# A change to a kernel

A Trainium2 kernel in raw Bass. Each change is traced through the code before it is run; then its result is given, and at the end why.

## The inputs

From the reference program:

~~~python
D_MODEL = 1024
BATCH = 1
SEQ = 256
DEPTH = 2
HEAD_DIM = 64
N_MEM = 256
MEM_HEADS = 4
CROSS_WIDTH = MEM_HEADS * HEAD_DIM
MIX_WIDTH = 12 * HEAD_DIM
ATTN_WIDTH = MIX_WIDTH + CROSS_WIDTH
EPS = 1e-6
NEG = -1e30
MLA_HEADS = 12
MLA_Q_RANK = 384
MLA_KV_RANK = 256
MLA_NOPE = 64
MLA_ROPE = 32
MLA_V = 64
MLA_QK = MLA_NOPE + MLA_ROPE
ROPE_THETA = 10000.0
Q_BLOCK = 128
MLA_IN = MLA_Q_RANK + MLA_KV_RANK + MLA_ROPE + CROSS_WIDTH
SWA_Q_HEADS = 12
SWA_KV_HEADS = 4
SWA_GROUP = SWA_Q_HEADS // SWA_KV_HEADS
WINDOW = 128
SWA_IN = (SWA_Q_HEADS + 2 * SWA_KV_HEADS) * HEAD_DIM + CROSS_WIDTH
D_FF = 4 * D_MODEL
N_MLA_LAYERS = (DEPTH + 1) // 2
N_SWA_LAYERS = DEPTH // 2
CHUNK = 64
CONV_WIDTH = D_MODEL // 2
LRU_WIDTH = D_MODEL // 2
CONV_GROUPS = CONV_WIDTH // HEAD_DIM
LRU_HEADS = LRU_WIDTH // HEAD_DIM
SHORT_CONV_K = 3
LRU_CONV_K = 4
RG_C = 8.0
SB_HEADS = D_MODEL // HEAD_DIM
D_FF_2 = ((8 * D_MODEL // 3 + 255) // 256) * 256
N_MOD = 6
def setup_inputs(seed=0):
    out = dict(first_inputs(seed))
    for name, value in second_inputs(seed + 1).items():
        if name != "x":
            out[name + "_2"] = value
    return out
def setup_inputs(seed=0):
    import zlib
    import numpy as np
    out = dict(_drawn_inputs(seed))
    spreads = {}
    factors = {'attn_norm_g': 6.198,
     'mem_norm_g': 8.0,
     'mla_q_norm_g': 8.0,
     'mla_kv_norm_g': 8.0,
     'swa_sinks': 14.894,
     'l0_mix_norm_2': 4.887,
     'l0_conv_b_b_2': 45.053,
     'l0_rg_a_b_2': 64.0,
     'l0_rg_x_b_2': 64.0,
     'l0_ffn_norm_2': 26.592,
     'l1_mix_norm_2': 149.292,
     'l1_q_norm_2': 200.0,
     'l1_k_norm_2': 200.0,
     'l1_ffn_norm_2': 37.253}
    for name, (base, spread) in spreads.items():
        noise = np.random.default_rng([zlib.crc32(name.encode()), seed]).standard_normal(out[name].shape)
        drawn = base * np.exp(spread * noise) if base else spread * noise
        out[name] = __import__('jax').numpy.asarray(drawn.astype(out[name].dtype))
    for name, factor in factors.items():
        out[name] = (out[name] * factor).astype(out[name].dtype)
    return out
~~~

## The kernel

This version passes the check below. Parts that the changes do not touch are left out, as marked.

~~~python
from contextlib import ExitStack
import math
import concourse.bass as bass
from concourse import mybir
F32 = mybir.dt.float32
F32R = mybir.dt.float32r
I32 = mybir.dt.int32
ALU = mybir.AluOpType
ACT = mybir.ActivationFunctionType
AX = mybir.AxisListType
P = 128
T = 256
NT = T // P
D = 1024
KD = D // P
# ... lines 16 to 19 left out
MLA_HEADS, QR, KVR, ROPE = 12, 384, 256, 32
# ... lines 21 to 25 left out
FF = 4 * D
GB = 256
SLOT = KD * BANK
# ... lines 29 to 41 left out
SHAPES = {"w_uq": (3, MLA_HEADS * QK), "w_ukv": (2, MLA_HEADS * 2 * HD), "swa": (KD, 384),
          "ffn_down0": (11, 256), "ffn_down1": (11, 256)}
SHAPE = [SHAPES.get(name, (KD, BANK)) for name, slots, _, _ in STREAM for _ in range(slots)]
SHAPE[FIRST_SLOT["w_in"] + 1] = (KD, QR + KVR + ROPE + CROSS - BANK)
# ... lines 46 to 52 left out
NORMS = [("mem", KD), ("attn0", KD), ("qn", 3), ("kvn", 2), ("mlp0", KD), ("attn1", KD), ("mlp1", KD),
         ("final", KD), ("mix0", KD), ("ffn0", KD), ("mix1", KD), ("ffn1", KD)]
MODULATED = {"mix0": (0, 0), "ffn0": (0, 1), "mix1": (1, 0), "ffn1": (1, 1)}
NORM_AT = {name: k for k, (name, _) in enumerate(NORMS)}
def squares(c):
    return 4 if c == KD else 1
def pieces(c):
    if c == KD:
        return [[0], [1], [2, 3], [4, 5], [6, 7]]
    return [list(range(a, min(a + 2, c))) for a in range(0, c, 2)]
NORM_SQ = [sum(squares(c) for name, c in NORMS[:k] if name != "mix0") for k in range(len(NORMS) + 1)]
SPLIT_NORMS = [c if name != "final" else 0 for name, c in NORMS]
NORM_PIECES = [sum(len(pieces(c)) for c in SPLIT_NORMS[:k]) for k in range(len(NORMS) + 1)]
ADA_GROUP = {"w_o0": 0, "up0": 1, "down0": 5, "swa": 9, "w_o1": 10, "up1": 11, "down1": 15, "gate_up0": 19}
HIDDEN_BEFORE = {"0": 0, "1": 16, "ffn0": 32, "ffn1": 43}
HEADS = [("mla", 0, h) for h in range(MLA_HEADS)] + [("cross", 0, h) for h in range(MEM_HEADS)] \
# ... lines 69 to 74 stand in the diff
    return hc % (MLA_HEADS + MEM_HEADS) % 3
def build(nc, a, out):
    ctx = ExitStack()
    with ctx:
        def sb(name, shape, dt=F32):
            return ctx.enter_context(nc.sbuf_tensor(name, shape, dt))
        def sem(name):
            return ctx.enter_context(nc.semaphore(name))
        raw = sb("raw", [P, 2, SLOT])
        w_hi = sb("w_hi", [P, 2, SLOT], F32R)
        w_lo = sb("w_lo", [P, 2, SLOT], F32R)
        ada_raw = sb("ada_raw", [P, 2, 2, BANK])
        xT = sb("xT", [P, KD, T])
        h_hi = sb("h_hi", [P, KD, T], F32R)
        gained_sq = nc.alloc_sbuf_tensor_at("gained_sq", [P, KD, T], F32, offset=nc.sbuf_base - 4 * KD * T)
        h_lo = sb("h_lo", [P, KD, T], F32R)
        h_full = nc.alloc_sbuf_tensor_at("h_full", [P, KD, T], F32, offset=nc.sbuf_base - 4 * KD * T)
# ... lines 92 to 99 left out
        modg = sb("modg", [P, 2, 2, KD])
# ... lines 101 to 110 left out
        silu_c = sb("silu_c", [P, KD])
# ... lines 112 to 116 left out
        def at(name, first, shape, dt=F32):
            return nc.alloc_sbuf_tensor_at(name, shape, dt, offset=arena_at + 4 * first)
        rows_mem = at("rows_mem", 3648, [P, NT, D])
        rows_x = at("rows_x", 5952, [P, NT, D])
        memT = at("memT", 8256, [P, KD, T])
        sq = at("sq", 10304, [P, KD, T])
# ... lines 123 to 139 left out
        sq_c = at("sq_c", 9792, [P, 3, T])
        cq_hi = at("cq_hi", 10560, [P, 3, T], F32R)
        cq_lo = at("cq_lo", 11328, [P, 3, T], F32R)
        ckv_hi = at("ckv_hi", 12096, [P, 2, T], F32R)
        ckv_lo = at("ckv_lo", 12608, [P, 2, T], F32R)
        cqT = at("cqT", 13120, [P, 3, T])
        ckvT = at("ckvT", 13888, [P, 2, T])
        rope_tmp = at("rope_tmp", 9792, [P, 4, NT, MLA_HEADS, HALF])
# ... lines 148 to 155 stand in the diff
        swa_v = at("swa_v", 2048, [P, NT, 4 * HD])
        qx1 = at("qx1", 2560, [P, 2, T])
        probs1 = at("probs1", 3072, [P, 3, BANK])
        probsT1 = at("probsT1", 8192, [P, 3, BANK])
        dist = at("dist", 4608, [P, 3 * P])
        alibi = at("alibi", 4992, [P, 2, 384])
        swa_kT_swapped = at("swa_kT_swapped", 12352, [P, 2, T])
        o_rows1 = at("o_rows1", 5760, [P, NT, D])
# ... lines 164 to 177 left out
        sb_qT = at("sb_qT", 6144, [P, KD, T])
        sb_kT = at("sb_kT", 8192, [P, KD, T])
# ... lines 180 to 186 left out
        ps = ctx.enter_context(nc.psum_tensor("ps", [P, 8, BANK], F32))
        NORM_BANK, ADA_BANK = 6, 7
        GAINED_BANK = 5
        SCORE_BANKS, TURNED_BANKS = (2, 3, 0), (4, 5, 1)
        vec_loaded, mem_loaded, x_loaded, pos_loaded = sem("vec_loaded"), sem("mem_loaded"), sem("x_loaded"), sem("pos_loaded")
        rg_loaded = sem("rg_loaded")
        raw_loaded = [sem("raw_loaded0"), sem("raw_loaded1")]
        split_hi, split_lo = sem("split_hi"), sem("split_lo")
# ... lines 195 to 200 stand in the diff
        vec_cols, resid_ready = sem("vec_cols"), sem("resid_ready")
        norm_sq, norm_sum, norm_total = sem("norm_sq"), sem("norm_sum"), sem("norm_total")
        gained = sem("gained")
        norm_var, norm_y, norm_h, norm_hi, norm_lo = (sem("norm_var"), sem("norm_y"), sem("norm_h"),
                                                      sem("norm_hi"), sem("norm_lo"))
        lam_log, decay_rates, gqk_ready, dist_ready = sem("lam_log"), sem("decay_rates"), sem("gqk_ready"), sem("dist_ready")
        angles, sines, rope_done = sem("angles"), sem("sines"), sem("rope_done")
        scores, biased, exped, probs_turned, probs_copied, heads_done, o_copied = (
            sem("scores"), sem("biased"), sem("exped"), sem("probs_turned"), sem("probs_copied"),
            sem("heads_done"), sem("o_copied"))
        alibi_ready, sink_arg, sink_exp = sem("alibi_ready"), sem("sink_arg"), sem("sink_exp")
        mix_turned, mix_full, mix_hi, mix_lo = sem("mix_turned"), sem("mix_full"), sem("mix_hi"), sem("mix_lo")
        hid_sq, hid_hi, hid_lo = sem("hid_sq"), sem("hid_hi"), sem("hid_lo")
        xr_ready, gates, gates_out, decay, tanh_done, gain_sq, gain = (
            sem("xr_ready"), sem("gates"), sem("gates_out"), sem("decay"), sem("tanh_done"), sem("gain_sq"), sem("gain"))
        qk_sq, qk_var, qk_y, qk_scaled, qk_turned, qk_out = (
            sem("qk_sq"), sem("qk_var"), sem("qk_y"), sem("qk_scaled"), sem("qk_turned"), sem("qk_out"))
        z_ready, z_soft, sp_ready, sp_masked, u_ready, sums_ready, logw_ready, w_exped, w_masked = (
            sem("z_ready"), sem("z_soft"), sem("sp_ready"), sem("sp_masked"), sem("u_ready"), sem("sums_ready"),
            sem("logw_ready"), sem("w_exped"), sem("w_masked"))
        q_out, k_out, qk_banks = sem("q_out"), sem("k_out"), sem("qk_banks")
        out_copied, stored = [sem("out_copied0"), sem("out_copied1")], sem("stored")
# ... lines 223 to 228 left out
        def ring(buf, slot, kc, cols):
            return buf[:, slot, 0:kc * cols].rearrange("p (c n) -> p c n", c=kc)
        class Slot:
            def __init__(self, phase, j, i=None, step=0):
                n = FIRST_SLOT[phase] + j
                grow = (lambda per, first: first) if i is None else (lambda per, first: i * (step * per) + first)
                self.slot = n % 2
                self.first = n < 2
                self.kc, self.cols = SHAPE[n]
                self.words = self.kc * self.cols
# ... lines 239 to 243 left out
        def turn(phase, j, i=None, step=0):
            return FIRST_TURN[phase] + j if i is None else i * step + (FIRST_TURN[phase] + j)
# ... lines 246 to 258 left out
        for key, name in (("rga_b", "l0_rg_a_b_2"), ("rgx_b", "l0_rg_x_b_2")):
            load_rows(rows_a, a[name].rearrange("(c two) j -> c (two j)", two=2), COL_A[key])
# ... lines 261 to 264 left out
        for key, name in (("gq", "l1_q_norm_2"), ("gk", "l1_k_norm_2")):
            for half in range(2):
                vector_loads.append((rows_b[COL_B[key]:COL_B[key] + 1, half * HD:(half + 1) * HD],
                                     a[name].rearrange("(o d) -> o d", o=1)))
        @block.sync
        def _(sp):
            def load(s, src):
                if not s.first:
                    sp.wait_ge(split_lo, s.free)
                kc = s.kc
                to, cut = ring(raw, s.slot, kc, s.cols), kc // 2
                sp.dma_start(to[:, 0:cut, :], src[:, 0:cut, :]).then_inc(raw_loaded[s.slot], 16)
                sp.dma_start(to[:, cut:kc, :], src[:, cut:kc, :]).then_inc(raw_loaded[s.slot], 16)
# ... lines 278 to 291 left out
            def load_columns(phase, w, slots, order=None):
                for j in range(slots):
                    at_block = order[j] if order else j
                    load(Slot(phase, j), k_major(w)[:, :, at_block * BANK:(at_block + 1) * BANK])
            def load_mlp(l):
# ... lines 297 to 300 left out
                with sp.Fori(0, 2) as i:
                    for j in range(4):
                        load(Slot(f"down{l}", j, i, 4), w_down[:, j * KD:(j + 1) * KD, bass.ds(i * BANK, BANK)])
            def load_ffn(l):
                gate, up, down = (k_major(a[f"l{l}_ffn_w_{x}_2"]) for x in ("gate", "up", "down"))
                def load_pair(s, first):
                    both = ring(raw, s.slot, KD, 2 * GB)
                    sp.wait_ge(split_lo, s.free)
                    sp.dma_start(both[:, :, 0:GB], gate[:, :, bass.ds(first, GB)]).then_inc(raw_loaded[s.slot], 16)
                    sp.dma_start(both[:, :, GB:2 * GB], up[:, :, bass.ds(first, GB)]).then_inc(raw_loaded[s.slot], 16)
# ... lines 311 to 314 left out
                with sp.Fori(0, 4) as i:
                    for j in range(2):
                        load(Slot(f"ffn_down{l}", j, i, 2), down[:, j * 11:(j + 1) * 11, bass.ds(i * 256, 256)])
            load_columns("w_o0", a["w_o"][0], 2)
# ... lines 319 to 321 left out
            load_columns("w_o1", a["w_o"][1], 2)
# ... lines 323 to 335 left out
        def _(pool):
# ... lines 337 to 349 left out
            for f in range(HALF):
                last = nc.gpsimd.memset(inv_freq[:, f:f + 1], float(10000.0 ** (-(f * 2.0) / ROPE)))
            last.then_inc(consts, 1)
            ada = [k_major(a[f"l{l}_ada_w_2"]) for l in range(2)]
            def ada_load(l, slot, group, quarter, m):
                if not (isinstance(m, int) and m < 2):
                    pool.wait_ge(ada_step, m * 2 - 2)
                pool.dma_start(ada_raw[:, slot, :, :], ada[l][:, 2 * quarter:2 * quarter + 2, group])\
                    .then_inc(ada_loaded[slot], 16)
            def ada_loads(first, last):
                cut = 12 * (first // 12)
                with pool.Fori(first, last) as g:
# ... lines 362 to 364 left out
            def ada_pair(group, half):
                for u in range(2):
                    at_group = slice(group % 12 * BANK, (group % 12 + 1) * BANK)
                    ada_load(group // 12, u, at_group, 2 * half + u, 4 * group + 2 * half + u)
# ... lines 369 to 383 left out
            pool.wait_ge(parts_done, parts_through(FIRST_SLOT["lru_in"] - 1))
            step(nc.gpsimd.memset(rg_w[:, :, :, :], 0.0), 8)
            for g, w in enumerate((a["l0_rg_a_w_2"], a["l0_rg_x_w_2"])):
                for half in range(2):
                    pool.dma_start(rg_w[half * HD:(half + 1) * HD, g, :, half * HD:(half + 1) * HD],
                                   w.rearrange("(b two) i j -> two i b j", two=2)[half]).then_inc(rg_loaded, 16)
            ada_loads(19, 23)
            ada_pair(23, 1)
            pool.wait_ge(parts_done, parts_through(FIRST_SLOT["qkv"] - 1))
# ... lines 393 to 399 left out
            mask = strict[:, :].unsqueeze(1).to_broadcast([P, 2, P])
# ... lines 401 to 415 left out
        def wait_pair(eng, name, q):
# ... lines 417 to 420 left out
            elif name == "mix1":
                for b in range(2):
                    eng.wait_ge(acc_out[b], turn("ffn_down0", q) + 1)
            elif name in ("qn", "kvn"):
                wait_source(eng, name)
            else:
                phase = {"mlp0": "w_o0", "attn1": "down0", "mlp1": "w_o1", "final": "down1", "ffn0": "lru_out",
                         "ffn1": "sb_out"}[name]
                eng.wait_ge(acc_out[q % 2], turn(phase, q // 2) + 1)
        def wait_source(eng, name):
# ... lines 431 to 434 left out
            else:
                last = {"qn": turn("w_in", 0), "kvn": turn("w_in", 1), "mlp0": turn("w_o0", 1), "attn1": turn("down0", 1),
                        "mlp1": turn("w_o1", 1), "final": turn("down1", 1), "ffn0": turn("lru_out", 1),
                        "mix1": turn("ffn_down0", 3), "ffn1": turn("sb_out", 1), "out": turn("ffn_down1", 3)}[name]
                eng.wait_ge(acc_out[0], last + 1)
                eng.wait_ge(acc_out[1], last + 1)
# ... lines 441 to 449 left out
        def _(act):
            steps = [0]
            def link(ins):
                steps[0] += 1
                ins.then_inc(act_step, 1)
                act.wait_ge(act_step, steps[0])
            def split(s, halves=(0, 1)):
                act.wait_ge(raw_loaded[s.slot], s.loaded)
                if not s.first:
                    act.wait_ge(parts_done, s.used)
                for half in halves:
                    cut = slice(half * s.words // 2, (half + 1) * s.words // 2)
                    nc.scalar.activation(w_hi[:, s.slot, cut], raw[:, s.slot, cut], ACT.Copy).then_inc(split_hi, 1)
            def norm(name, used=None, before_parts=None, meanwhile=None):
# ... lines 464 to 485 left out
                if used is not None:
                    before_parts()
                    act.wait_ge(parts_done, used)
# ... lines 489 to 499 left out
            def acc(b, cols=BANK):
                return ps[:, b, 0:cols]
            def wait_part(s, b):
                act.wait_ge(parts_done, wait_count(s, b))
# ... lines 504 to 525 left out
            nc.scalar.activation(silu_c[:, :], col_a[:, COL_A["c"]:COL_A["c"] + KD], ACT.Silu).then_inc(sines, 1)
# ... lines 527 to 535 left out
            for g in range(3):
                act.wait_ge(parts_done, Slot("w_uq", 0).before + 2 * g + 1)
# ... lines 538 to 541 left out
            for g in range(3):
                act.wait_ge(parts_done, Slot("w_ukv", 0).before + 2 * g + 1)
# ... lines 544 to 579 left out
            def heads(first, last):
                for hc in range(first, last + 1):
                    if hc < last:
# ... lines 583 to 596 left out
            def mlp(l):
                norm(f"mlp{l}")
                split(Slot(f"up{l}", 1))
                for j in range(8):
                    s = Slot(f"up{l}", j)
                    for b in range(2):
# ... lines 603 to 606 left out
                        act.wait_ge(acc_out[b], turn(f"up{l}", j) + 1)
                        nc.scalar.activation(full, full, ACT.Square).then_inc(hid_sq, 1)
                        act.wait_ge(hid_sq, 16 * l + 2 * j + b + 1)
                        nc.scalar.activation(a_hi[:, at_pair, :], full, ACT.Copy).then_inc(hid_hi, 1)
                    split(Slot(f"up{l}", j + 2))
                for j in range(7):
                    split(Slot(f"down{l}", j + 2))
# ... lines 614 to 616 left out
            for j in range(4):
                wait_part(Slot("swa", j), 0)
                two = acc(0).rearrange("p (c t) -> p c t", c=2)
                if j < 2:
                    nc.scalar.activation(swa_qT[:, 3 * j:3 * j + 2, :], two, ACT.Copy, scale=-HD ** -0.5).then_inc(acc_out[0], 1)
                elif j == 2:
                    nc.scalar.activation(swa_kT_swapped[0:HD, :, :], two[HD:P], ACT.Copy)
                    nc.scalar.activation(swa_kT_swapped[HD:P, :, :], two[0:HD], ACT.Copy)
                    nc.scalar.activation(swa_kT[:, :, :], two, ACT.Copy).then_inc(acc_out[0], 1)
                else:
                    nc.scalar.activation(qx1[:, :, :], two, ACT.Copy, scale=-HD ** -0.5).then_inc(acc_out[0], 1)
# ... lines 628 to 664 left out
            act.wait_ge(parts_done, parts_through(FIRST_SLOT["lru_in"] + 4))
            for n, q in enumerate(LRU_PAIRS):
                if q < 2:
                    act.wait_ge(acc_out[q], turn("lru_in", 4) + 1)
# ... lines 669 to 674 left out
            def ffn(l):
# ... lines 676 to 678 left out
                for j in range(11):
# ... lines 680 to 682 left out
                    act.wait_ge(acc_out[1], turn(f"gate_up{l}", j) + 1)
                    nc.scalar.activation(a_hi[:, at_pair, :], a_full[:, at_pair, :], ACT.Copy).then_inc(hid_hi, 1)
# ... lines 685 to 694 left out
            def qk_rows(j):
                part, half = j // 2, j % 2
                for b in range(2):
# ... lines 698 to 701 left out
                    nc.scalar.activation(sb_rows[:, part, b, half * BANK:(half + 1) * BANK], acc(b), ACT.Copy).then_inc(acc_out[b], 1)
                    if part < 2:
                        if j >= 1:
                            act.wait_ge(qk_var, j)
                        act.wait_ge(acc_out[b], turn("qkv", j) + 1)
                        nc.scalar.activation(sb_sq[:, b, :], sb_rows[:, part, b, half * BANK:(half + 1) * BANK], ACT.Square).then_inc(qk_sq, 1)
# ... lines 708 to 750 left out
        def _(dve):
            steps = [0]
            def link(ins):
                steps[0] += 1
                ins.then_inc(dve_step, 1)
                dve.wait_ge(dve_step, steps[0])
            def split(s, halves=(0, 1)):
                for half in halves:
                    cut = slice(half * s.words // 2, (half + 1) * s.words // 2)
                    dve.wait_ge(split_hi, s.split + (half + 1))
                    nc.vector.tensor_tensor(w_lo[:, s.slot, cut], raw[:, s.slot, cut], w_hi[:, s.slot, cut].bitcast(F32),
# ... lines 762 to 771 left out
            def norm(name, used=None, summed=False, before_low=None, meanwhile=None):
# ... lines 773 to 776 left out
                if c == KD:
# ... lines 778 to 791 left out
                if name in gains:
                    cols, key, first = gains[name]
                    gain_of = lambda ch: cols[:, COL_A[key] + first + ch:COL_A[key] + first + ch + 1]
# ... lines 795 to 808 left out
                for q, chunks in enumerate(pieces(c)):
# ... lines 810 to 812 left out
                    if used is not None and q == 1:
                        before_low()
                        dve.wait_ge(parts_done, used)
# ... lines 816 to 822 left out
            def final_and_mix0():
# ... lines 824 to 845 left out
                def low(q):
                    dve.wait_ge(norm_hi, NORM_PIECES[k2] + q + 1)
                    for ch in pieces(KD)[q]:
# ... lines 849 to 854 left out
                for q, chunks in enumerate(pieces(KD)):
# ... lines 856 to 863 left out
                low(len(pieces(KD)) - 1)
            def wait_part(s, b):
                dve.wait_ge(parts_done, wait_count(s, b))
            def two(bank):
                return ps[:, bank, :].rearrange("p (c t) -> p c t", c=2)
            def sum_before(following, j, b):
                if (j, b) == (1, 0) and following:
                    sum_squares(following)
            def add_to_residual(phase, j, following=None):
                for b in range(2):
# ... lines 874 to 880 stand in the diff
                    wait_part(Slot(phase, j), b)
                    for ch in range(2):
                        x = xT[:, 4 * j + 2 * b + ch, :]
                        g = 16 + 4 * j + 2 * b + ch
                        ins = nc.vector.scalar_tensor_tensor(x, ps[:, b, ch * T:(ch + 1) * T], mod[:, l, g:g + 1], x,
                                                             ALU.mult, ALU.add)
                    ins.then_inc(acc_out[b], 1)
                    sum_before(following, j, b)
            for q in range(4):
                dve.wait_ge(turned, 1 + q)
                nc.vector.tensor_copy(memT[:, 2 * q:2 * q + 2, :], two(2 + q)).then_inc(unturned, 1)
# ... lines 892 to 921 left out
            def mem_values(l, values):
                wait_part(Slot("mem", l), 1)
                nc.vector.tensor_copy(values[:, :, :], two(1)).then_inc(acc_out[1], 1)
# ... lines 925 to 941 left out
            for g in range(3):
                dve.wait_ge(parts_done, Slot("w_uq", 0).before + 2 * g + 2)
# ... lines 944 to 947 left out
            def rope(src, to, heads):
                c, sn = (x[:, :, :].unsqueeze(2).to_broadcast([P, NT, heads, HALF]) for x in (cosT, sinT))
# ... lines 950 to 956 left out
            for g in range(3):
                dve.wait_ge(parts_done, Slot("w_ukv", 0).before + 2 * g + 2)
# ... lines 959 to 961 left out
                if g == 0:
                    dve.wait_ge(sines, 3)
                    dve.wait_ge(acc_out[1], turn("w_uq", 2) + 1)
                    rope(krow[:, :, :].unsqueeze(2), krot[:, :, :].unsqueeze(2), 1)
                    dve.wait_ge(acc_out[0], turn("w_uq", 2) + 1)
                    rope(q_rows[:, :, :, HD:QK], q_rows[:, :, :, HD:QK], MLA_HEADS)
            nc.vector.tensor_copy(k_rows[:, :, :, HD:QK],
                                  krot[:, :, :].unsqueeze(2).to_broadcast([P, NT, MLA_HEADS, ROPE])).then_inc(rope_done, 1)
# ... lines 970 to 973 left out
            def bias_head(hc):
                kind, l, h = HEADS[hc]
                g, j, bank = hc // 4, hc % 4, SCORE_BANKS[lane(hc)]
# ... lines 977 to 979 left out
                if kind == "cross":
                    nc.vector.tensor_reduce(negmax[:, g, :, j], two(bank), AX.X, ALU.min).then_inc(biased, 1)
# ... lines 982 to 987 left out
                for t, cut in enumerate((slice(0, P), slice(P, 3 * P))):
                    ins = nc.vector.tensor_tensor_reduce(p[:, cut], ps[:, bank, cut], bias[:, cut], 1.0, start, ALU.add,
                                                         ALU.min, negmax[:, g, t, j:j + 1])
                ins.then_inc(biased, 1)
            def group_out(g, rows_to, first):
# ... lines 993 to 998 left out
                nc.vector.tensor_tensor(rows_to[:, :, first:first + 4 * HD].rearrange("p t (h d) -> p t h d", h=4),
                                        ps[:, 6 + g % 2, :].rearrange("p (t h d) -> p t h d", t=NT, h=4),
                                        rsum[:, :, :].unsqueeze(3).to_broadcast([P, NT, 4, HD]), ALU.mult).then_inc(o_copied, 1)
                dve.wait_ge(o_copied, g + 1)
            def heads(first, last, rows_to, begun=0):
                for hc in range(first, last + 2):
                    if hc < last:
# ... lines 1006 to 1009 left out
                        if hc % 4 == 3 and HEADS[hc][0] == "swa":
# ... lines 1011 to 1013 left out
                            nc.vector.tensor_tensor(sinkexp[:, :, :], negmax[:, g, :, :],
                                                    sink[:, h:h + 4].unsqueeze(1).to_broadcast([P, NT, 4]), ALU.add)\
# ... lines 1016 to 1024 left out
            def ada_unit(m, slot, quarter, loads):
                dve.wait_ge(ada_loaded[slot], loads)
                for q in range(2):
                    w, c = ada_raw[:, slot, q, :], silu_c[:, 2 * quarter + q:2 * quarter + q + 1]
# ... lines 1029 to 1034 left out
            def ada_units(phase, j, i=None):
                slot_no = 2 * ADA_GROUP[phase] + j
# ... lines 1037 to 1043 left out
            def ada_keep(first, last):
                ada_group_done(last)
                link(nc.vector.tensor_copy(ada_cols[:, 4 * first:4 * last], ps[:, ADA_BANK, 4 * first:4 * last]))
            def modulation(l):
                c = COL_B[f"ada_b{l}"]
                link(nc.vector.tensor_tensor(mod[:, l, :], ada_cols[:, 48 * l:48 * (l + 1)], col_b[:, c:c + 48], ALU.add))
                for q, key in enumerate((f"mix{l}", f"ffn{l}")):
                    ins = nc.vector.scalar_tensor_tensor(modg[:, l, q, :], mod[:, l, 8 + 24 * q:16 + 24 * q], 1.0,
                                                         col_a[:, COL_A[key]:COL_A[key] + KD], ALU.add, ALU.mult)
                link(ins)
            heads(0, 16, o_rows0)
            mix_low(0, [two(2 + q) for q in range(4)])
# ... lines 1056 to 1061 left out
            def mlp(l):
                ada_group_done(ADA_GROUP[f"w_o{l}"] + 1)
                norm(f"mlp{l}", summed=True)
                split(Slot(f"up{l}", 1))
                def hidden(i):
                    grow = (lambda per, first: first) if i is None else (lambda per, first: i * per + first)
                    for j in range(2):
                        for b in range(2):
                            at_pair = slice(4 * j + 2 * b, 4 * j + 2 * b + 2) if i is None else bass.ds(i * 8 + (4 * j + 2 * b), 2)
                            dve.wait_ge(hid_hi, grow(4, HIDDEN_BEFORE[str(l)] + 2 * j + b + 1))
                            nc.vector.tensor_tensor(a_lo[:, at_pair, :], a_full[:, at_pair, :],
                                                    a_hi[:, at_pair, :].bitcast(F32), ALU.subtract).then_inc(hid_lo, 1)
# ... lines 1074 to 1079 left out
                for j in range(8):
                    ada_units(f"down{l}", j)
                    if j % 4 == 3:
                        add_to_residual(f"down{l}", j // 4, following=("attn1", "final")[l])
                    if j < 7:
                        split(Slot(f"down{l}", j + 2))
                ada_group_done(ADA_GROUP[f"down{l}"] + 4)
# ... lines 1087 to 1109 left out
            mix_low(1, [two(2 + q) for q in range(4)])
# ... lines 1111 to 1121 left out
            def conv(to, src, taps, cols, key, bias=None, signal=None):
                for k in range(taps):
                    for c in range(4):
                        w = cols[:, key + 4 * k + c:key + 4 * k + c + 1]
# ... lines 1126 to 1135 left out
            for b in range(2):
                dve.wait_ge(acc_out[b], turn("lru_in", 0) + 1)
# ... lines 1138 to 1141 left out
            for b in range(2):
                wait_part(Slot("lru_in", 2), b)
                cut = slice(2 * b, 2 * b + 2)
                dve.wait_ge(acc_out[b], turn("lru_in", 1) + 1)
                nc.vector.tensor_tensor(conv_in[:, cut, 2:2 + T], gate_c[:, cut, :], two(b), ALU.mult).then_inc(acc_out[b], 1)
                dve.wait_ge(acc_out[b], turn("lru_in", 2) + 1)
# ... lines 1148 to 1161 left out
            dve.wait_ge(acc_out[0], turn("lru_in", 3) + 1)
            dve.wait_ge(acc_out[1], turn("lru_in", 3) + 1)
# ... lines 1164 to 1167 left out
            for q in range(2):
                wait_part(Slot("lru_in", 4), q)
                cut = slice(2 * q, 2 * q + 2)
                nc.vector.tensor_tensor(y_mix[:, cut, :], y_mix[:, cut, :], two(q), ALU.mult).then_inc(acc_out[q], 1)
# ... lines 1172 to 1176 left out
            def ffn(l):
                norm(f"ffn{l}", summed=True)
                split(Slot(f"gate_up{l}", 1))
                def hidden(j, i=None):
# ... lines 1181 to 1186 left out
                    dve.wait_ge(parts_done, s.before + 2)
                    dve.wait_ge(acc_out[0], grow(turn(f"gate_up{l}", j) + 1))
                    nc.vector.tensor_tensor(full, full, two(1), ALU.mult).then_inc(acc_out[1], 1)
                    dve.wait_ge(hid_hi, grow(HIDDEN_BEFORE[f"ffn{l}"] + j + 1))
                    nc.vector.tensor_tensor(a_lo[:, at_pair, :], full, a_hi[:, at_pair, :].bitcast(F32),
                                            ALU.subtract).then_inc(hid_lo, 1)
                    split(ahead)
                def add(i):
                    for b in range(2):
                        dve.wait_ge(parts_done, i * 4 + (Slot(f"ffn_down{l}", 1).before + b + 1))
                        if isinstance(i, int):
# ... lines 1198 to 1205 stand in the diff
                for j in (8, 9, 10):
                    hidden(j)
                if l == 0:
                    ada_keep(19, 24)
                    modulation(1)
                with dve.Fori(0, 3) as i:
                    split(Slot(f"ffn_down{l}", 2, i, 2))
# ... lines 1213 to 1221 left out
            for j in range(6):
                if j < 4:
                    part, half = j // 2, j % 2
# ... lines 1225 to 1235 left out
                    for b in range(2):
                        x = sb_rows[:, part, b, half * BANK:(half + 1) * BANK].rearrange("p (h d) -> p h d", h=8)
                        ins = nc.vector.tensor_tensor(x, x, sb_ms[:, 3, b, :].unsqueeze(2).to_broadcast([P, 8, HD]), ALU.mult)
# ... lines 1239 to 1259 left out
            mix_low(3, [two(2 + q) for q in range(4)])
# ... lines 1261 to 1269 left out
        def _(pe):
            def product(to, sh, sl, mh, ml, first, last):
                nc.tensor.matmul(to, sh, mh, start=first, stop=False, skip_group_check=True)
                nc.tensor.matmul(to, sh, ml, start=False, stop=False, skip_group_check=True)
                return nc.tensor.matmul(to, sl, mh, start=False, stop=last, skip_group_check=True)
            def features(s, b, blocks, hi, lo, first=True, last=True, chunk=0):
                wh, wl = ring(w_hi, s.slot, s.kc, s.cols), ring(w_lo, s.slot, s.kc, s.cols)
                for q, block_of in enumerate(blocks):
                    for c in range(s.kc):
# ... lines 1279 to 1284 stand in the diff
                cut = slice(t * P, (t + 1) * P)
                for c in range(s.kc):
                    ins = product(to, hi[:, c, cut], lo[:, c, cut], wh[:, c, col:col + n], wl[:, c, col:col + n],
                                  first and c == 0, last and c == s.kc - 1)
                return ins
            def at_col(col):
                return lambda w, c: w[:, c, col:col + P]
            def wait_acc(b, t):
                pe.wait_ge(acc_out[b], t)
            def norm_sum_all(name):
                k = NORM_AT[name]
                pe.wait_ge(norm_sum, k + 1)
                wide = NORMS[k][1] == KD
                ins = nc.tensor.matmul(ps[:, NORM_BANK, 0:T], ones[:, :], scratch[:, 0, :], start=True, stop=not wide)
                if wide:
                    pe.wait_ge(norm_sq, NORM_SQ[k + 1])
                    for ch in (KD - 2, KD - 1):
                        ins = nc.tensor.matmul(ps[:, NORM_BANK, 0:T], ones[:, :], norm_io(name)[1][:, ch, :], start=False,
                                               stop=ch == KD - 1)
# ... lines 1304 to 1306 left out
            def ada_reduce(group):
                pe.wait_ge(ada_step, group * 8 + 8)
                for q in range(4):
                    col = group * 4 + q
                    to = ps[:, ADA_BANK, col:col + 1] if isinstance(group, int) else ps[:, ADA_BANK, bass.ds(col, 1)]
# ... lines 1312 to 1314 left out
            def two_bank_slot(phase, j, i=None, step=0, reduce=None):
                s = Slot(phase, j, i, step)
                pe.wait_ge(split_lo, s.split + 2)
                for b in range(2):
                    if b and reduce is not None:
                        ada_reduce(reduce)
                    wait_acc(b, turn(phase, j, i, step))
                    features(s, b, [at_col((2 * b + q) * P) for q in range(2)], h_hi, h_lo).then_inc(parts_done, 1)
            def four_blocks(phase, slots, first=0):
                for j in range(first, slots):
                    two_bank_slot(phase, j)
            def as_chunks_arrive(phase, name, work=None, order=range(4)):
                s = Slot(phase, 0)
                wh, wl = ring(w_hi, s.slot, s.kc, s.cols), ring(w_lo, s.slot, s.kc, s.cols)
                if isinstance(name, int):
                    low_part, before, arriving = mix_lo, 4 * name, [[2 * q, 2 * q + 1] for q in order]
                else:
                    low_part, before, arriving = norm_lo, NORM_PIECES[NORM_AT[name]], pieces(KD)
                if work is None:
                    work = [("features", (2 * b * P, (2 * b + 1) * P)) for b in range(2)]
                regions = []
                for b, (kind, *what) in enumerate(work):
                    if kind == "features":
                        regions.append([(ps[:, b, q * T:(q + 1) * T],
                                         lambda c, col=col: (wh[:, c, col:col + P], wl[:, c, col:col + P], h_hi[:, c, :], h_lo[:, c, :]))
                                        for q, col in enumerate(what[0])])
                    else:
                        col, n, tiles = what
                        regions.append([(ps[:, b, to:to + n],
                                         lambda c, t=t: (h_hi[:, c, t * P:(t + 1) * P], h_lo[:, c, t * P:(t + 1) * P],
                                                         wh[:, c, col:col + n], wl[:, c, col:col + n]))
                                        for t, to in tiles])
                pe.wait_ge(split_lo, s.split + 2)
                for b in range(2):
                    if turn(phase, 0):
                        wait_acc(b, turn(phase, 0))
                for p, chunks in enumerate(arriving):
                    pe.wait_ge(low_part, before + p + 1)
                    for b in range(2):
# ... lines 1354 to 1357 left out
                        if chunks is arriving[-1]:
                            ins.then_inc(parts_done, 1)
            def turn_pair(bank, src, ncols=P):
                for ch in range(2):
                    for t in range(NT):
                        ins = nc.tensor.transpose(ps[0:ncols, bank, ch * T + t * P:ch * T + (t + 1) * P], src(ch, t), ident[:, :])
# ... lines 1364 to 1376 left out
            as_chunks_arrive("mem", "mem", [("features", (0, P)), ("rows", CROSS, CROSS, [(0, 0), (1, T)])])
# ... lines 1378 to 1380 left out
            features(s, 0, [at_col(0), at_col(P)], h_hi, h_lo).then_inc(parts_done, 1)
            norm_sum_all("attn0")
            wait_acc(1, 1)
            token_rows(s, ps[:, 1, 0:T], 0, CROSS, CROSS, h_hi, h_lo, last=False)
            token_rows(s, ps[:, 1, T:2 * T], 1, CROSS, CROSS, h_hi, h_lo, first=False).then_inc(parts_done, 1)
            as_chunks_arrive("w_in", "attn0")
            s, t = Slot("w_in", 1), turn("w_in", 1)
            pe.wait_ge(split_lo, s.split + 2)
            wait_acc(0, t)
            features(s, 0, [at_col(0), at_col(P + ROPE)], h_hi, h_lo).then_inc(parts_done, 1)
            norm_sum_all("qn")
            wait_acc(1, t)
            features(s, 1, [at_col(2 * P + ROPE)], h_hi, h_lo, last=False)
            for tile in range(NT):
                ins = token_rows(s, ps[:, 1, T + tile * ROPE:T + (tile + 1) * ROPE], tile, P, ROPE, h_hi, h_lo,
                                 first=False, last=tile == 1)
            ins.then_inc(parts_done, 1)
            norm_sum_all("kvn")
            for phase, name, hi, lo, n in (("w_uq", "qn", cq_hi, cq_lo, 4 * QK), ("w_ukv", "kvn", ckv_hi, ckv_lo, 8 * HD)):
                s = Slot(phase, 0)
                wait_norm(name)
                pe.wait_ge(split_lo, s.split + 2)
                for g in range(3):
                    for tile in range(NT):
                        wait_acc(tile, turn(phase, g))
                        token_rows(s, ps[:, tile, 0:n], tile, g * n, n, hi, lo).then_inc(parts_done, 1)
            pe.wait_ge(rope_done, 1)
            pe.wait_ge(resid_ready, 4)
            for c in range(2):
                pe.wait_ge(acc_out[c], turn("w_ukv", 2) + 1)
# ... lines 1411 to 1417 left out
            def score_head(hc):
# ... lines 1419 to 1422 left out
                if kind == "cross":
                    rows_of = slice(h % 2 * HD, (h % 2 + 1) * HD)
                    q, k = (qx0 if l == 0 else qx1)[rows_of, h // 2, :], (mem_k0 if l == 0 else mem_k1)[rows_of, h // 2, :]
                    nc.tensor.matmul(s[:, 0:T], q[:, 0:P], k, start=True, stop=False, skip_group_check=True)
                    nc.tensor.matmul(s[:, T:2 * T], q[:, P:T], k, start=False, stop=True, skip_group_check=True).then_inc(scores, 1)
# ... lines 1428 to 1435 left out
                nc.tensor.matmul(s[:, 0:P], q[:, 0:P], k[:, 0:P], start=True, stop=False, skip_group_check=True)
                nc.tensor.matmul(s[:, P:3 * P], q[:, P:T], k, start=False, stop=True, skip_group_check=True).then_inc(scores, 1)
# ... lines 1438 to 1448 left out
            def values_head(hc):
# ... lines 1450 to 1456 left out
                for n, (qt, kt) in enumerate(blocks):
# ... lines 1458 to 1463 left out
                    ins = nc.tensor.matmul(ps[:, 6 + g % 2, qt * T + j * HD:qt * T + (j + 1) * HD], p[:, n * P:(n + 1) * P], v,
                                           start=j == 0 and n == 0, stop=j == 3 and n == len(blocks) - 1, skip_group_check=True)
                ins.then_inc(heads_done, 1)
            def heads(first, last, begun=0, values_ready=None):
                for hc in range(first + begun, first + 2):
                    score_head(hc)
                for hc in range(first, last + 1):
                    if hc + 2 < last:
# ... lines 1472 to 1474 left out
                    if hc < last:
# ... lines 1476 to 1489 left out
            def mlp(l):
                norm_sum_all(f"mlp{l}")
                as_chunks_arrive(f"up{l}", f"mlp{l}")
                two_bank_slot(f"up{l}", 1)
                with pe.Fori(1, 4) as i:
                    two_bank_slot(f"up{l}", 0, i, 2, reduce=i + (ADA_GROUP[f"up{l}"] - 1))
                    two_bank_slot(f"up{l}", 1, i, 2)
                for i in range(2):
                    for j in range(4):
                        s = Slot(f"down{l}", 4 * i + j)
# ... lines 1500 to 1511 stand in the diff
            as_chunks_arrive("swa", "attn1", [("features", (0, P)), ("features", (2 * P,))])
            for j in range(1, 4):
                s, t = Slot("swa", j), turn("swa", j)
                pe.wait_ge(split_lo, s.split + 2)
                wait_acc(0, t)
                blocks = [at_col(0), at_col(P)] if j < 3 else [at_col(P), at_col(2 * P)]
                features(s, 0, blocks, h_hi, h_lo).then_inc(parts_done, 1)
# ... lines 1519 to 1525 left out
                if j < 2:
                    features(s, 1, [at_col(2 * P)], h_hi, h_lo).then_inc(parts_done, 1)
                else:
                    col = 2 * P if j == 2 else 0
                    token_rows(s, ps[:, 1, 0:P], 0, col, P, h_hi, h_lo, last=False)
                    token_rows(s, ps[:, 1, P:2 * P], 1, col, P, h_hi, h_lo, first=False).then_inc(parts_done, 1)
            pe.wait_ge(kept_columns, 1)
            pe.wait_ge(acc_out[0], turn("swa", 3) + 1)
            heads(16, 32, begun=2, values_ready=turn("swa", 3) + 1)
# ... lines 1535 to 1542 left out
            for ch in (0, KD - 2, KD - 1):
                ins = nc.tensor.matmul(ps[:, GAINED_BANK, 0:T], ones[:, :], gained_sq[:, ch, :], start=ch == 0, stop=ch == KD - 1)
# ... lines 1545 to 1549 left out
            for g in range(2):
                for c in range(4):
                    ins = nc.tensor.matmul(ps[:, 2 + 2 * g + c // 2, c % 2 * T:(c % 2 + 1) * T], rg_w[:, g, c, :], xr[:, c, :],
                                           start=c % 2 == 0, stop=c % 2 == 1, skip_group_check=True)
# ... lines 1554 to 1558 left out
            def ffn(l):
# ... lines 1560 to 1563 left out
                    two_bank_slot(f"gate_up{l}", 0, i, 2, reduce=i + 18 if l == 0 else None)
                    two_bank_slot(f"gate_up{l}", 1, i, 2)
                two_bank_slot(f"gate_up{l}", 10, reduce=23 if l == 0 else None)
                def down(i):
                    for j in range(2):
                        s = Slot(f"ffn_down{l}", j, i, 2)
                        pe.wait_ge(hid_lo, HIDDEN_BEFORE[f"ffn{l}"] + (6 if j == 0 else 11))
                        pe.wait_ge(split_lo, s.split + 2)
# ... lines 1572 to 1578 stand in the diff
            norm_sum_all("mix1")
            def turn_qk(j):
                pe.wait_ge(qk_scaled, j + 1)
                for q in range(2):
                    if j >= 2:
                        pe.wait_ge(qk_out, 2 * (j - 2) + q + 1)
                    turn_pair(2 + 2 * (j % 2) + q, lambda ch, t: sb_rows[:, j // 2, t, (4 * (j % 2) + 2 * q + ch) * P:
                                                                         (4 * (j % 2) + 2 * q + ch + 1) * P]).then_inc(qk_turned, 1)
            def z_head(h):
# ... lines 1588 to 1591 left out
                nc.tensor.matmul(z[:, 0:T], sb_kT[rows_of, c, 0:P], sb_qT[rows_of, c, :], start=True, stop=False,
                                 skip_group_check=True)
                nc.tensor.matmul(z[:, T:T + P], sb_kT[rows_of, c, P:T], sb_qT[rows_of, c, P:T], start=False, stop=True,
                                 skip_group_check=True).then_inc(z_ready, 1)
            as_chunks_arrive("qkv", "mix1", [("rows", 0, BANK, [(b, 0)]) for b in range(2)])
            for j in range(1, 6):
                s, t = Slot("qkv", j), turn("qkv", j)
                pe.wait_ge(split_lo, s.split + 2)
                for b in range(2):
# ... lines 1601 to 1605 left out
                    token_rows(s, ps[:, b, :], b, 0, BANK, h_hi, h_lo).then_inc(parts_done, 1)
                if 1 <= j < 5:
                    turn_qk(j - 1)
            pe.wait_ge(acc_out[0], turn("qkv", 5) + 1)
            pe.wait_ge(pool_step, 12)
            def sum_head(h):
# ... lines 1612 to 1615 left out
                nc.tensor.matmul(to[:, 0:384], suffix[:, :], sp_of, start=True, stop=False, skip_group_check=True)
                nc.tensor.matmul(to[:, P:T], ones[:, :], sp_of[:, T:T + P], start=False, stop=True,
                                 skip_group_check=True).then_inc(sums_ready, 1)
            def sb_values(h):
# ... lines 1620 to 1623 left out
                for n, (qt, kt) in enumerate(((0, 0), (1, 0), (1, 1))):
                    ins = nc.tensor.matmul(ps[:, 6 + g % 2, qt * T + j * HD:qt * T + (j + 1) * HD],
                                           sb_u[:, h % 4, n * P:(n + 1) * P], sb_rows[:, 2, kt, h * HD:(h + 1) * HD],
                                           start=j == 0 and n == 0, stop=j == 3 and n == 2, skip_group_check=True)
                ins.then_inc(heads_done, 1)
            for h in range(SB_HEADS + 2):
                if h == 2:
                    pe.wait_ge(acc_out[1], turn("qkv", 5) + 1)
# ... lines 1632 to 1663 left out
~~~

## The check

Each version is built for the chip and then run in the instruction-level simulator with its race detector on. The run must end, and the outputs must be finite and agree with the reference within bounds. A version can fail by a data race, a semaphore race, a deadlock, NaN or inf, wrong values, a read of memory that it has not written, or a refusal by the build. The simulator fills memory that was never written with NaN and refuses most reads of bytes that still belong to an earlier tile.

## Change 1, to the kernel above

~~~diff
--- before.py
+++ after.py
@@ -69,6 +69,7 @@
     + [("swa", 1, h) for h in range(SWA_HEADS)] + [("cross", 1, h) for h in range(MEM_HEADS)]
 SPLIT_AFTER = (3, 6)
 SB_HEADS = 16
+DOWN_BANKS = ((0, 2), (4, 2))
 LRU_ORDER = (4, 1, 2, 3, 0)
 LRU_PAIRS = (2, 3, 0, 1)
 def lane(hc):
@@ -148,8 +149,8 @@
         inv_freq = at("inv_freq", 15936, [P, HALF])
         angle = at("angle", 15952, [P, 5, NT * HALF])
         o_rows0 = at("o_rows0", 5952, [P, NT, D])
-        a_hi = at("a_hi", 0, [P, FF // P, T], F32R)
-        a_lo = at("a_lo", 8192, [P, FF // P, T], F32R)
+        a_both = at("a_both", 0, [P, 2, FF // P, T], F32R)
+        a_hi, a_lo = a_both[:, 0, :, :], a_both[:, 1, :, :]
         a_full = at("a_full", 8192, [P, FF // P, T])
         swa_qT = at("swa_qT", 0, [P, 6, T])
         swa_kT = at("swa_kT", 1536, [P, 2, T])
@@ -195,6 +196,7 @@
         parts_done = sem("parts_done")
         acc_out = [sem("acc_out0"), sem("acc_out1")]
         ada_loaded = [sem("ada_loaded0"), sem("ada_loaded1")]
+        half_added = sem("half_added")
         ada_step, ada_reduced, kept_columns = sem("ada_step"), sem("ada_reduced"), sem("kept_columns")
         consts, dve_step, act_step, pool_step = sem("consts"), sem("dve_step"), sem("act_step"), sem("pool_step")
         turned, unturned = sem("turned"), sem("unturned")
@@ -874,7 +876,12 @@
                     s = Slot(phase, j if phase.startswith("w_o") else 4 * j + 3)
                     wait_part(s, b)
                     x = xT[:, 4 * j + 2 * b:4 * j + 2 * b + 2, :]
-                    nc.vector.tensor_tensor(x, x, two(b), ALU.add).then_inc(acc_out[b], 1)
+                    if phase.startswith("w_o"):
+                        nc.vector.tensor_tensor(x, x, two(b), ALU.add).then_inc(acc_out[b], 1)
+                    else:
+                        first = DOWN_BANKS[j][b]
+                        link(nc.vector.tensor_tensor(x, x, ps[:, first:first + 2, 0:T], ALU.add))
+                        nc.vector.tensor_tensor(x, x, ps[:, first:first + 2, T:2 * T], ALU.add).then_inc(acc_out[b], 1)
                     sum_before(following, j, b)
             def add_gated(phase, j, l, following=None):
                 for b in range(2):
@@ -1198,8 +1205,14 @@
                             x, g = xT[:, 2 * i + b, :], mod[:, l, 40 + 2 * i + b:41 + 2 * i + b]
                         else:
                             x, g = xT[:, bass.ds(i * 2 + b, 1), :], mod[:, l, bass.ds(i * 2 + (40 + b), 1)]
-                        y = ps[:, b, 0:T] if isinstance(i, int) else ps[:, b, 0:T].unsqueeze(1)
-                        nc.vector.scalar_tensor_tensor(x, y, g, x, ALU.mult, ALU.add).then_inc(acc_out[b], 1)
+                        for half in range(2):
+                            y = ps[:, b, half * T:(half + 1) * T]
+                            y = y if isinstance(i, int) else y.unsqueeze(1)
+                            ins = nc.vector.scalar_tensor_tensor(x, y, g, x, ALU.mult, ALU.add)
+                            if half == 0:
+                                ins.then_inc(half_added, 1)
+                                dve.wait_ge(half_added, i * 2 + (8 * l + b + 1))
+                        ins.then_inc(acc_out[b], 1)
                 with dve.Fori(0, 4) as i:
                     for j in range(2):
                         hidden(j, i)
@@ -1279,6 +1292,14 @@
                         ins = product(ps[:, b, q * T:(q + 1) * T], block_of(wh, c), block_of(wl, c),
                                       hi[:, chunk + c, :], lo[:, chunk + c, :],
                                       first and q == 0 and c == 0, last and q == len(blocks) - 1 and c == s.kc - 1)
+                return ins
+            def block_beside(s, bank, block_of, first, last, chunk):
+                wh, wl = ring(w_hi, s.slot, s.kc, s.cols), ring(w_lo, s.slot, s.kc, s.cols)
+                for c in range(s.kc):
+                    nc.tensor.matmul(ps[:, bank, :].rearrange("p (two t) -> p two t", two=2), block_of(wh, c),
+                                     a_both[:, :, chunk + c, :], start=first and c == 0, stop=False, skip_group_check=True)
+                    ins = nc.tensor.matmul(ps[:, bank, 0:T], block_of(wl, c), a_hi[:, chunk + c, :], start=False,
+                                           stop=last and c == s.kc - 1, skip_group_check=True)
                 return ins
             def token_rows(s, to, t, col, n, hi, lo, first=True, last=True):
                 wh, wl = ring(w_hi, s.slot, s.kc, s.cols), ring(w_lo, s.slot, s.kc, s.cols)
@@ -1500,12 +1521,13 @@
                         pe.wait_ge(hid_lo, HIDDEN_BEFORE[str(l)] + 4 * (j + 1))
                         pe.wait_ge(split_lo, s.split + 2)
                         for b in range(2):
-                            if j == 0:
+                            if j == 0 and (i == 0 or b == 1):
                                 wait_acc(b, turn(f"down{l}", i))
                             if b == 1 and j % 2 == 0:
                                 ada_reduce(ADA_GROUP[f"down{l}"] + 2 * i + j // 2 - 1)
-                            features(s, b, [at_col((2 * b + q) * P) for q in range(2)], a_hi, a_lo, first=j == 0, last=j == 3,
-                                     chunk=KD * j).then_inc(parts_done, 1)
+                            for q in range(2):
+                                ins = block_beside(s, DOWN_BANKS[i][b] + q, at_col((2 * b + q) * P), j == 0, j == 3, KD * j)
+                            ins.then_inc(parts_done, 1)
                 ada_reduce(ADA_GROUP[f"down{l}"] + 3)
             mlp(0)
             norm_sum_all("attn1")
@@ -1572,7 +1594,7 @@
                         for b in range(2):
                             if j == 0:
                                 wait_acc(b, i + turn(f"ffn_down{l}", 0))
-                            features(s, b, [at_col(b * P)], a_hi, a_lo, first=j == 0, last=j == 1, chunk=11 * j).then_inc(parts_done, 1)
+                            block_beside(s, b, at_col(b * P), j == 0, j == 1, 11 * j).then_inc(parts_done, 1)
                 with pe.Fori(0, 4) as i:
                     down(i)
             ffn(0)
~~~

### Trace

1. The hunks, in order.
 - `DOWN_BANKS = ((0, 2), (4, 2))`: a table of first PSUM banks.
 - `a_both` [P, 2, 32, 256] at arena word 0 replaces two tensors; `a_hi` and `a_lo` become views of it.
 - `half_added`: a new semaphore.
 - `add_to_residual`: for "down", two vector adds over two banks each, linked by `dve_step`.
 - ffn `add(i)`: two half adds from bank `b`, linked by `half_added`.
 - `block_beside`: a 512-column product into a whole bank plus a 256-column product into its first half.
 - PE `down` in `mlp`: banks from `DOWN_BANKS`, and a narrower `wait_acc` condition.
 - PE `down` in `ffn`: `block_beside` on bank `b`.

2. `a_both`. FF // P = 4096 / 128 = 32, so each half has 32*256 = 8192 words. `a_both[:, 0]` covers words 0..8191 and `a_both[:, 1]` covers 8192..16383, which are the old offsets of `a_hi` and `a_lo`. `a_full` still lies on 8192, shared with `a_lo` as before. No byte moves, and F32R is kept for the matmul operand.

3. Is `block_beside` legal and arithmetically right? The output `ps[:, bank, :]` seen as [P, 2, 256] is 512 fp32, one bank; the moving operand `a_both[:, :, chunk + c, :]` is [P, 2, 256]. The first half receives w_hi·a_hi, the second w_hi·a_lo, and the second matmul adds w_lo·a_hi to columns 0..255. `start` holds only at `first and c == 0`, on the matmul covering all 512 columns. The Trainium skill's PSUM page says a `first_mm` matmul clears the written bits of the whole bank over the quadrants written; later matmuls in that bank therefore add correctly. The three products are those of `product`; summing the halves gives the same value. The arithmetic closes.

4. Chunk coverage. For `mlp`, j = 0, 1, 3 give chunks 0..7, 8..15, 24..31, behind `hid_lo` at base + 4, 8, 16. Each at_pair is two chunks, so base + 4 covers chunks 0..7. For `ffn`, `11 * j` gives 0..10 and 11..21, behind base + 6 and base + 11, which cover 12 and 22 chunks. `hid_lo` follows `hid_hi`, so both halves of `a_both` are written.

5. The new residual adds. For j = 0, b = 0, `ps[:, 0:2, 0:T]` is [P, 2, 256], matching `x` [P, 2, 256]; one input is PSUM, the other SBUF. The second add reads `x` just written, and `link` waits on `dve_step` between them. j = 0, b = 1 reads banks 2, 3; j = 1 reads 4, 5 and then 2, 3. These match the PE's `DOWN_BANKS[i][b] + q`. `acc_out[b]` still rises once per turn, on the second add; the vector queue is FIFO.

6. The `half_added` counts. For l = 0: i = 0 waits 1 (b = 0) and 2 (b = 1), i = 1 waits 3 and 4, i = 3 waits 7 and 8. For l = 1, i = 0, b = 0 waits 9. Eight increments come per layer, all from the vector engine, each followed by its own wait, so the value is exact. An `i` that is not an int, the `Fori` value, gives the `unsqueeze(1)` shape [P, 1, 256] as before. This closes.

7. Now the PE waits in `mlp`'s down, bank by bank. Trip i = 1, b = 0 writes banks 4, 5 with no `wait_acc`. The printed down code last used banks 0..3, so i = 0 left them alone; `mix_low(0, [two(2 + q) ...])` read them before w_o. w_o's chunks arrive behind `mix_lo` per `as_chunks_arrive`, so those reads precede. Trip i = 1, b = 1 reuses banks 2, 3 after `wait_acc(1, turn(down, 1))`, which follows the vector engine's second add of i = 0, b = 1. Both close.

8. Trip i = 0, j = 0, b = 0 writes banks 0 and 1, since `DOWN_BANKS[0][0] + q` is 0 then 1. Its only accumulator wait is `wait_acc(0, turn(f"down{l}", 0))`, on `acc_out[0]`. Who last used bank 1? `two_bank_slot` for up slot 7 writes `features(s, b, ...)` into bank 1 for b = 1, and that result is evacuated with an increment of `acc_out[1]`: the scalar engine's loop waits `act.wait_ge(acc_out[b], turn(f"up{l}", j) + 1)` before its Square. Is that read ordered before the new write to bank 1?

9. Candidates for an ordering.
 - `acc_out[0]` at turn(down, 0): it reports that up 7's b = 0 bank was read. The scalar loop then does Square and Copy for b = 0 before reaching b = 1, so this value precedes the bank 1 read.
 - `hid_lo` at base + 4: the first two up slots, long past.
 - `split_lo` for down 0: the scalar loop's `split(Slot(f"up{l}", j + 2))` reaches down 0 at j = 6, ahead of up 7's activations. The vector side's split lines in `hidden` are left out, but its printed later loop begins at down 2, the same two-slot lead.
 - `wait_acc(1, ...)` inside up 7 itself: only reports up 6's read of bank 1.
 - `ada_reduce` in this trip: stands under `b == 1`, after the bank 1 writes, and waits on `ada_step`.
 None covers the read of up 7's bank 1.

10. The first `acc_out[1]` wait at turn(down, 0) comes with b = 1, after q = 1 has already written all of bank 1 with `start=True`. Formerly that same wait guarded bank 1, as `features(s, 1, ...)` stood behind it. The write of bank 1 moved ahead of its guard.

11. Could running time hide it? Bank 0's sixteen matmuls come first, so the reader may often have finished. That is not an order: the PE and the reading engine share no wait there. The Trainium skill states that engines run independently unless a semaphore stands between them, and that PE writes against another engine's read of one bank collide. The same trip recurs for l = 1.

12. After down, swa's bank 0 and bank 1 uses wait on `acc_out` past turn(down, 1); banks 2..5 were read before those increments. The ffn's `down(i)` keeps bank `b` under `wait_acc(b, ...)`, so its larger footprint stays guarded.

13. Weighing: arithmetic, counts and shapes close. The unguarded write of bank 1 in the first down trip, against the evacuation of up 7's second bank, lacks an order on every schedule. If the read were overtaken, values would be wrong too, but the race detector should report the unordered pair first. The forecast is a data race in PSUM.

Verdict before the run: it fails with a data race (chance of passing: 7 in 100).

### Result

The version failed with a data race.

~~~text
PsumBankConflict: PSUM bank conflict (core 0): Activation READ(ps) and the earlier PE WRITE(ps) both use PSUM bank 1, partitions 0-31, and nothing orders them: the earlier instruction is PE instruction #1738 and engine Activation is only synchronized with PE instructions through #1719.
Prior Instruction I-6335 :  PE Matmult out=[dt.float32@ps_set+512:[[4096, 128], [1, 512]]] in=[dt.float32r@a_both_83_set+256:[[16384, 128], [8192, 2], [1, 256]], dt.float32r@w_hi_set+640:[[8192, 128], [1, 128]]] start_tensor_calc=False stop_tensor_calc=False tile_size=(128, 128) tile_position=(0, 0) 
Current Instruction I-1339 : ACT Activation wait:S[parts_done]>=40 out=[dt.float32@a_full_84_set+7680:[[8192, 128], [1, 512]]] in=[dt.float32@ps_set+512:[[4096, 128], [1, 512]], 0, 1, 0] func=ActivationFunctionType.Relu  update:S[acc_out1]++1
~~~

## Trying a fix

Steps 8 to 10 found it. The PE write at `ps_set+512`, bank 1, reading `a_both` at 256 and `w_hi` at 640, is chunk 1, `q` = 1 of the first down trip. The Activation, waiting `parts_done` >= 40, is the Relu read that raises `acc_out1`.

~~~diff
--- before.py
+++ after.py
@@ -1522,4 +1522,6 @@
                         pe.wait_ge(split_lo, s.split + 2)
                         for b in range(2):
+                            if i == 0 and j == 0 and b == 0:
+                                wait_acc(1, turn(f"down{l}", i))
                             if j == 0 and (i == 0 or b == 1):
                                 wait_acc(b, turn(f"down{l}", i))
~~~

The PE now waits on both accumulator semaphores before banks 0 and 1 are written in the first down trip, in both layers. The awaited `acc_out[1]` increment needs only up slot 7's product, already issued, so no cycle arises. No count or space changes. The remaining risk is a second conflict in banks 2 to 5, whose earlier readers partly stand in left-out lines, or one in the feed-forward adds; the printed waits appear to cover them. Chance of passing: 87 in 100.

The patched version passed the check.

The pass confirms that `acc_out[1]` was the missing guard; the patched version was not run on a chip. The patch cures the fault and keeps the change whole. It gives up the overlap of bank 0's sixteen matmuls with the Relu that reads bank 1: the same wait between `q` = 0 and `q` = 1 would hold back bank 1 alone. At `i == 0`, the old `acc_out[1]` wait under `b == 1` is now redundant.

## Why change 1 failed

A PE write into a PSUM bank needs an order after that bank's last read by another engine, where they share partitions of one quadrant, even if the two touch different columns. The message names the shared bank and partitions and the missing order, and the Trainium skill's PSUM page says that simultaneous accesses of one bank and quadrant raise an error, at disjoint columns too, and can corrupt reads. Before the change bank 1 was written under `b == 1` alone, behind its own wait. On a chip the result could go wrong whenever the Relu is late.

The trace in hindsight. The forecast of a data race was right, and steps 8 to 10 decided it. Step 8 took the evacuating read from a wait, since the Relu line is left out; the message prints it. Step 7's order for banks 4 and 5 rests partly on the left-out body of `mix_low`. The patched version keeps those banks without a wait at i = 1, b = 0, and its pass shows that the checker raises no objection there, nor to the arithmetic, shapes and `half_added` counts of steps 3 to 6. The wrong values that step 13 mentions were not seen in any run.

To carry over. When a change spreads one iteration's output over more PSUM banks, list for each bank the last access by another engine and the semaphore it raises, and check that the PE waits for a count that includes that increment, or for one that is reached only after it, before the first write to that bank, not merely later in the same trip.
